# A change to a kernel

A Trainium2 kernel in raw Bass. Each change is traced through the code before it is run; then its result is given, and at the end why.

## The inputs

From the reference program:

~~~python
D_MODEL = 1024
BATCH = 1
SEQ = 256
DEPTH = 2
DEC_BATCH = 8
DEC_SEQ = 8
PAST_LEN = 2048
PAGE_SIZE = 128
BRANCH_W = D_MODEL
N_BRANCH = 3
D_FF = ((8 * D_MODEL // 3 + 127) // 128) * 128
CHUNK = 128
EPS = 1e-6
RET_HEADS = 8
RET_DK = BRANCH_W // RET_HEADS
RET_DV = BRANCH_W // RET_HEADS
RET_GN_EPS = 1e-5
ROPE_BASE = 10000.0
SSM_HEADDIM = 64
SSM_HEADS = BRANCH_W // SSM_HEADDIM
SSM_GROUPS = 2
SSM_STATE = 128
CONV_W = 4
CONV_DIM = BRANCH_W + 2 * SSM_GROUPS * SSM_STATE
RWKV_HEADDIM = 64
RWKV_HEADS = BRANCH_W // RWKV_HEADDIM
LORA_W = 64
LORA_A = 64
LORA_G = 128
RWKV_PROJ = 3 * BRANCH_W + LORA_W + LORA_A + LORA_G
RWKV_GN_EPS = 64e-5
N_MEM = 256
X_HEADS = 4
X_HEAD_DIM = D_MODEL // X_HEADS
RET_PROJ = 4 * BRANCH_W
SSM_PROJ = BRANCH_W + CONV_DIM + SSM_HEADS
GATE_PROJ = N_BRANCH * D_MODEL
PROJ = RET_PROJ + SSM_PROJ + RWKV_PROJ + GATE_PROJ
PROJ_SPLITS = [RET_PROJ, RET_PROJ + SSM_PROJ, RET_PROJ + SSM_PROJ + RWKV_PROJ]
~~~

The reference program's inputs, by name, type and shape:

~~~text
x_prompt: float32 [1, 256, 1024]
x_sample: float32 [8, 8, 1024]
mem_prompt: float32 [1, 256, 1024]
state_ret: float32 [2, 8, 8, 128, 128]
state_ssm: float32 [2, 8, 16, 64, 128]
state_conv: float32 [2, 8, 3, 1536]
state_rwkv: float32 [2, 8, 16, 64, 64]
state_shift: float32 [2, 8, 1, 3328]
cache_mem_k: float32 [2, 8, 256, 4, 256]
cache_mem_v: float32 [2, 8, 256, 4, 256]
ffa_norm: float32 [2, 1024]
ffa_w1: float32 [2, 1024, 2816]
ffa_w3: float32 [2, 1024, 2816]
ffa_w2: float32 [2, 2816, 1024]
mix_norm: float32 [2, 1024]
w_in: float32 [2, 1024, 13072]
ssm_conv_w: float32 [2, 4, 1536]
ssm_conv_b: float32 [2, 1536]
ssm_dt_bias: float32 [2, 16]
ssm_a_log: float32 [2, 16]
ssm_d: float32 [2, 16]
ssm_norm: float32 [2, 1024]
rwkv_mu: float32 [2, 3328]
rwkv_w0: float32 [2, 1024]
rwkv_w_w2: float32 [2, 64, 1024]
rwkv_a0: float32 [2, 1024]
rwkv_w_a2: float32 [2, 64, 1024]
rwkv_w_g2: float32 [2, 128, 1024]
rwkv_k_k: float32 [2, 1024]
rwkv_k_a: float32 [2, 1024]
rwkv_r_k: float32 [2, 16, 64]
rwkv_lnx_g: float32 [2, 1024]
rwkv_lnx_b: float32 [2, 1024]
w_branch: float32 [2, 3, 1024, 1024]
w_out: float32 [2, 1024, 1024]
xattn_norm: float32 [2, 1024]
mem_norm: float32 [2, 1024]
xattn_wq: float32 [2, 1024, 1024]
xattn_wk: float32 [2, 1024, 1024]
xattn_wv: float32 [2, 1024, 1024]
xattn_wo: float32 [2, 1024, 1024]
ffb_norm: float32 [2, 1024]
ffb_w1: float32 [2, 1024, 2816]
ffb_w3: float32 [2, 1024, 2816]
ffb_w2: float32 [2, 2816, 1024]
final_norm: float32 [1024]
~~~

## The kernel

This version passes the check below. Parts that the changes do not touch are left out, as marked.

~~~python
from contextlib import ExitStack, nullcontext
import math
import numpy as np
import concourse.bass as bass
from concourse import mybir
from concourse.alu_op_type import AluOpType as ALU
F32, F32R = mybir.dt.float32, mybir.dt.float32r
ACT = mybir.ActivationFunctionType
AX_X = mybir.AxisListType.X
P = 128
D = 1024
KT = D // P
L = 2
TP = 256
# ... lines 15 to 26 left out
NCH = TP // C64
LEVELS = 5
# ... lines 29 to 51 left out
AHEAD = 2
# ... lines 53 to 60 left out
RANK = {_p: _i for _i, _p in enumerate(SPLIT)}
# ... lines 62 to 67 left out
def constants():
# ... lines 69 to 81 left out
    two = lambda m: np.concatenate([m, m]).astype(np.float64)
    same = s // SL == t // SL
# ... lines 84 to 91 left out
    for m in range(LEVELS + 1):
# ... lines 93 to 150 left out
    def mark(self, ins, marks, name):
        value = marks.hit(name)
        ins.then_inc(marks.sem, 1)
        self.eng.wait_ge(marks.sem, value)
# ... lines 155 to 165 left out
GROUPS = (0, 1)
# ... lines 167 to 169 left out
def two_ahead(first, then, n):
    return [(first, 0), (first, 1)] + [s for b in range(n) for s in ((then, b), (first, b + 2)) if s[1] < n]
def levels_of(c):
    return list(range(1, (SLEVELS if c == NCH else LEVELS) + 1))
def rwkv_steps(engine):
    out = []
    for c in range(NCH + 1):
# ... lines 177 to 183 stand in the diff
        for m in levels_of(c):
            add(("ux", m), "P")
            add(("y", m), "V")
            add(("xy", m), "P")
            add(("x", m), "V")
# ... lines 189 to 198 stand in the diff
        out += two_ahead("only", "updated", KT)
    if engine == "P":
        out += [("update", p) for p in range(KT)]
    return out
def ssd_steps(engine):
    out = {"P": ["tok"], "V": ["x", "u", "dt", "small", "tok", (0, "cumd")], "A": ["e", "ln", "exps", "negated"]}[engine]
    for tb in range(3):
# ... lines 206 to 210 left out
        if engine == "V":
            out += [(tb, "tr"), (tb, "xw")] + [(tb, "score", q) for q in range(4)] + [(tb, "y")]
            out += [(tb, "state"), (tb + 1, "cumd")] if tb < 2 else []
# ... lines 214 to 219 left out
    if engine == "V":
        out += ["gate", ("updated", 0), ("updated", 1), ("only", 2), ("updated", 2), ("updated", 3), ("only", 3),
                "done"] + [("updated", t) for t in range(4, NS)]
# ... lines 223 to 225 left out
def ret_steps(engine):
# ... lines 227 to 230 left out
    steps = [(tb, q) for tb in range(3) for q in range(2)]
    for m in range(6):
        out += [(*steps[m], "score")]
        out += [(*steps[m - 1], "out")] if 0 < m < 5 else []
# ... lines 235 to 260 left out
def build(nc, ins, outs):
    with ExitStack() as ctx:
# ... lines 263 to 274 left out
        omu = ctx.enter_context(nc.sbuf_tensor("omu", [P, RT], F32))
# ... lines 276 to 278 left out
        pendt = ctx.enter_context(nc.sbuf_tensor("chunk_decay", [P, KT * (NCH + NS)], F32))
        gp = ctx.enter_context(nc.psum_tensor("gemm_banks", [P, RING, 512], F32))
        mp = ctx.enter_context(nc.psum_tensor("mixer_banks", [P, 4, 512], F32))
        def bank(k):
            return mp[:, k, :] if k < 4 else gp[:, k - 4, :]
# ... lines 284 to 312 left out
        def head_rows(hh):
            return slice(64 * hh, 64 * hh + 64)
# ... lines 315 to 353 left out
        R = Region()
        mixed = R(RT, T)
        S = split(flat(mixed)[:, 24 * T:24 * T + KT * C64], KT, C64)
        AR = R(KT, NCH + 1, 2, C64)
        assert R.at >= FF_END
        Bt = R(KT, T)
# ... lines 360 to 367 stand in the diff
        r0 = Region(R.at)
        LW, Aa, E, E3 = [r0(KT, T) for _ in range(4)]
        Xc, XTc, Yc, RBc, RKc, Vc, Gc, SAc, YS, Lc, LkTc, Ktok, Btok = [R(KT, C64) for _ in range(13)]
        GSc = Lc
        samples_xy = Region(R.at - 13 * KT * C64)
        Vx, SAx = samples_xy(2, NS, C64), samples_xy(2, NS, C64)
        assert R.at <= AW - KT * T and r0.at <= AW - KT * T
        rw_g = rc
        pend, pends = split(pendt[:, 0:KT * NCH], KT, NCH), split(pendt[:, KT * NCH:], KT, NS)
        rr, kk_, vv = mixed[:, 0:8], mixed[:, 8:16], mixed[:, 16:24]
        wdad, gd = mixed[:, 24], mixed[:, 25]
        hsrc, hsize = {"rw": Bt}, {"rw": C64, "ret": P}
        def sample_state(b):
            return AR[:, :, b // 2, b % 2]
# ... lines 382 to 447 left out
        final_root, final_inv, final_done = (sem(f"final_{n}") for n in ("root", "inv", "done"))
# ... lines 449 to 464 left out
        rw = {e: marks(f"rwkv_{n}", rwkv_steps(e)) for e, n in (("P", "products"), ("V", "vector"), ("A", "copies"))}
# ... lines 466 to 472 left out
        ss = {e: marks(f"ssd_{n}", ssd_steps(e)) for e, n in (("P", "products"), ("V", "vector"), ("A", "scalar"))}
        rt = {e: marks(f"ret_{n}", ret_steps(e)) for e, n in (("P", "products"), ("V", "vector"), ("A", "scalar"))}
        gate_open = marks("gate_sigmoids", [0, 1, 2])
        at = {e: marks(f"att_{n}", att_steps(e)) for e, n in (("P", "products"), ("V", "vector"), ("A", "scalar"))}
# ... lines 477 to 504 left out
        def _(sp):
            sp.dma_start(x, ins["x"]).then_inc(x_here, 16)
            sp.dma_start(const[:], ins["const"]).then_inc(x_here, 16)
            def load(layer, slot, src, at, wait):
# ... lines 509 to 511 left out
                sp.dma_start(ring[:, slot, 0:n], src[layer, at]).then_inc(w_here[slot], 16)
# ... lines 513 to 515 left out
            with sp.Fori(0, L) as layer:
                at8 = at2 = 0
                filled = []
                for name, count in SEGS:
                    src, at0 = (ins["w2"], at2) if name in ("ffa2", "ffb2") else (ins["w"], at8)
# ... lines 521 to 526 left out
                    done = 0
                    if b == 0:
                        for c in range(RING):
                            load(layer, c, src, c, None)
                        done = RING
# ... lines 532 to 560 left out
        def _(pool):
            def save(dst, src):
                pool.dma_start(dst, src).then_inc(dma["stored"][0], 16)
# ... lines 564 to 576 left out
            with pool.Fori(0, L) as l:
# ... lines 578 to 582 left out
                pool.memset(bd, 0.0).then_inc(blocks_zeroed, 1)
# ... lines 584 to 594 left out
                for g in GROUPS:
                    pool.wait_ge(rw["V"].sem, rw["V"].value[(NCH - 1, "done", g)])
# ... lines 597 to 599 left out
                pool.wait_ge(rw["V"].sem, rw["V"].value[("updated", KT - 1)])
# ... lines 601 to 610 left out
                pool.wait_ge(hn_v.sem, hn_v.value[("rw", "done")])
# ... lines 612 to 620 left out
                pool.wait_ge(ss["V"].sem, ss["V"].value[(1, "state")])
                n += save(outs["p_ssm"][l], sst)
                for t, b in enumerate(IN_PAIRS):
                    if t == NS // 2:
                        pool.wait_ge(ss["V"].sem, ss["V"].value["done"])
                        pool.dma_start(outs["ssd"], rb).then_inc(dma["ssd_stored"][0], 16)
                    pool.wait_ge(ss["V"].sem, ss["V"].value[("updated", t)])
# ... lines 628 to 635 left out
                pool.wait_ge(rt["V"].sem, rt["V"].value[(1, 1, "out")])
                n += save(outs["p_ret"][l], Sp)
                for j in range(4):
                    if j == 1:
                        for s in range(STAGES):
                            pool.wait_ge(fill_stored[s], 16 * (FILLED // STAGES))
                        pool.wait_ge(hn_v.sem, hn_v.value[("ret", "done")])
# ... lines 643 to 646 left out
                    pool.wait_ge(rt["V"].sem, rt["V"].value[("update", j)])
# ... lines 648 to 670 left out
                pool.wait_ge(at["P"].sem, at["P"].value[("v", 1)])
# ... lines 672 to 677 left out
                    pool.wait_ge(at["P"].sem, at["P"].value[("s", 2 * NX + b - 6)])
                    load_k(b)
                for b in (5, 6, 7):
                    pool.wait_ge(at["P"].sem, at["P"].value[("o", 2 * NX + b - 5)])
# ... lines 682 to 689 left out
        def _(pe):
            mm, tr = nc.tensor.matmul, nc.tensor.transpose
            def projection(seg, n=T, tag=None):
                b, count = BASE[seg], dict(SEGS)[seg]
                def chunk(s, c, first):
                    pe.wait_ge(weights_high, c + (RANK[b] + 1))
                    pe.wait_ge(psum_free, c + (b + 1))
                    slot, dst = (RANK[b] + s) % AHEAD, gp[:, s, 0:n]
# ... lines 698 to 752 left out
            def fill(seg, count):
                for c in range(filled[seg], filled[seg] + count):
# ... lines 755 to 762 left out
                    slot, dst = RANK[pos] % AHEAD, fill_bank(seg, c)
# ... lines 764 to 777 left out
            def second_ff(seg):
                b, g0 = BASE[seg], gate_base[seg]
                for c in range(FT):
# ... lines 781 to 783 left out
                    for j, i, k in here:
# ... lines 785 to 788 left out
                        dst, w = gp[:, i % RING, 0:T], slice(j * P, (j + 1) * P)
                        mm(dst, w_high[:, slot, w], act_high[:, k], start=(k == 0), stop=False)
                        mm(dst, w_high[:, slot, w], act_low[:, k], start=False, stop=False)
                    pe.wait_ge(weights_split, RANK[b] + c + 1)
                    for j, i, k in here:
                        dst, w = gp[:, i % RING, 0:T], slice(j * P, (j + 1) * P)
                        ins_ = mm(dst, w_low[:, slot, w], act_high[:, k], start=False, stop=(k == FT - 1))
# ... lines 796 to 802 left out
            def sums(marks_, name, table, src, n=T, waits=(), at_=0):
                for m, v in waits:
                    pe.wait_ge(m, v)
                for k in range(KT):
                    ins_ = mm(mp[:, at_, 0:n], table, src(k), start=(k == 0), stop=(k == KT - 1))
# ... lines 808 to 815 left out
            def need(m, name):
                pe.wait_ge(m.sem, m.value[name])
            def lora(i):
# ... lines 819 to 823 left out
                c = slice(i * P, (i + 1) * P)
# ... lines 825 to 836 left out
            def tile_sums(marks_, name, table, src):
                for k in range(5):
                    ins_ = mm(bank(k), table, flat(src)[:, 512 * k:512 * k + 512], start=True, stop=True)
                hit(ins_, marks_, name)
            def gate_chunks(start, end):
                for c in range(start, end):
# ... lines 843 to 845 left out
                    slot, dst = RANK[pos] % AHEAD, gate_bank(c)
                    for k in range(KT):
                        w = slice(k * P, (k + 1) * P)
                        mm(dst, w_high[:, slot, w], in_high[:, k], start=(k == 0), stop=False)
                        mm(dst, w_high[:, slot, w], in_low[:, k], start=False, stop=False)
                    pe.wait_ge(weights_split, RANK[pos] + 1)
                    for k in range(KT):
                        w = slice(k * P, (k + 1) * P)
                        ins_ = mm(dst, w_low[:, slot, w], in_high[:, k], start=False, stop=(k == KT - 1))
# ... lines 855 to 857 left out
            def headnorm(tag, src, sq, table):
                tile_sums(hn_p, (tag, "mean"), K(table), src)
# ... lines 860 to 862 left out
            def rwkv():
# ... lines 864 to 867 left out
                fill("fill_rwkv", PREP_FILLS - 2)
                need(pre_v, "done")
                V, A, M = rw["V"], rw["A"], rw["P"]
                i2 = K("ident2")
                def heads(dst, w, src, start=True, stop=True):
                    for hh in range(2):
# ... lines 874 to 879 stand in the diff
                        for p in range(4 * g, 4 * g + 4):
                            q = p - 4 * g
                            ins_ = f(p, q)
                        hit(ins_, M, (c, name, g))
                    def view(g, k, lo, n=C64):
# ... lines 885 to 917 stand in the diff
                            each_pair(g, ("xy", m), xy)
                    if c == NCH:
                        arrived(pe, layer, "rwkv_states_here")
                        for g in GROUPS:
                            need(V, (c, ("x", SLEVELS), g))
                            def read(p, q):
                                for b in SAMPLES:
                                    for hh in range(2):
                                        r_ = head_rows(hh)
                                        ins_ = mm(split(view(g, 2, 0, 128)[r_, q], 2, C64)[:, :, b * SL:(b + 1) * SL],
                                                  sample_state(b)[r_, p], AR[r_, p, c, :, b * SL:(b + 1) * SL],
# ... lines 929 to 959 stand in the diff
                    need(V, ("only", p))
                    if p >= 2:
                        need(V, ("updated", p - 2))
                    st = bank(1 + 4 * (p % 2))[:, 0:512]
                    mm(st, Ktokbd[:, p], Vx[:, p % 2].rearrange("p a b -> p (a b)"), start=True, stop=False)
                    hit(mm(st, Btokbd[:, p], SAx[:, p % 2].rearrange("p a b -> p (a b)"), start=False, stop=True),
                        M, ("update", p))
                need(V, ("updated", KT - 1))
                headnorm("rw", Bt, E, "bones")
                fill("fill_rwkv", 4)
                need(hn_v, ("rw", "tail"))
            def ssd():
                V, A, M = ss["V"], ss["A"], ss["P"]
                def turn(tb):
                    c0, n = TBS[tb]
                    tc = slice(c0, c0 + n)
# ... lines 976 to 988 left out
                def cum(tb, q):
                    c0, n = TBS[tb]
                    if q < 2:
                        need(V, (tb, "cumd"))
                        need(A, "negated") if tb == 0 else need(V, (tb - 1, "state"))
# ... lines 994 to 1008 left out
                def read(tb):
# ... lines 1010 to 1014 left out
                    for g in range(2):
# ... lines 1016 to 1018 left out
                        else:
                            for b in IN_PAIRS:
                                rows = slice(32 * (b // 4), 32 * (b // 4) + 32)
# ... lines 1022 to 1039 left out
                def sample_update(j):
# ... lines 1041 to 1045 left out
                    for g in range(2):
                        for h in range(2):
                            rows = slice(32 * h, 32 * h + 32)
# ... lines 1049 to 1091 left out
            def retention():
# ... lines 1093 to 1104 left out
                steps = [(tb, q) for tb in range(3) for q in range(2)]
# ... lines 1106 to 1115 left out
                def out(m):
# ... lines 1117 to 1121 left out
                    for j in range(4):
                        hd = 4 * q + j
                        o = bank(2 + m % 2)[:, j * n:(j + 1) * n]
                        vt = vtk[0:n, tb, hd * P:(hd + 1) * P]
# ... lines 1126 to 1238 left out
                for name, u in att_steps("P"):
# ... lines 1240 to 1274 left out
        def _(act_):
            A_ = Engine(act_, own_act)
            f = nc.scalar.activation
            def need(m, name):
                act_.wait_ge(m.sem, m.value[name])
# ... lines 1280 to 1282 left out
            def weights(i, unit, pos):
# ... lines 1284 to 1287 left out
                f(w_high[:, slot], ring[:, s, 0:D], ACT.Copy).then_inc(weights_high, 1)
# ... lines 1289 to 1311 left out
            def silus(seg):
                b, g0 = BASE[seg], gate_base[seg]
                def silu(i, c):
# ... lines 1315 to 1319 left out
                    f(act_high[:, i * 2 + c // 2, :], act[:, i * 2 + c // 2, :], ACT.Copy).then_inc(acts_high, 1)
# ... lines 1321 to 1337 left out
            def fill(seg, count):
                for c in range(filled[seg], filled[seg] + count):
# ... lines 1340 to 1343 left out
                    f(stage[:, i % STAGES], fill_bank(seg, c), ACT.Copy).then_inc(psum_free, 1)
                    weights(0, RING, pos + AHEAD)
                filled[seg] += count
            def rwkv_columns():
                b = BASE["rwkv"]
                nc.scalar.preload_act_table_set("sigmoid_and_others")
                def gates(i):
# ... lines 1351 to 1353 left out
                    A_(f(rw_g[:, i], bank(2)[:, 0:T], ACT.Copy))
                    A_.mark(f(gain[:, i], Aa[:, i], ACT.Identity, bias=one_less[:, i:i + 1], scale=PR("k_a", i)), lora_act, i)
                def keys(i):
                    act_.wait_ge(psum_free, RING + b + 3 + i)
                    A_(f(Bt[:, i], kk_[:, i], ACT.Copy, scale=PR("k_k", i)))
                    square = f(E3[:, i], kk_[:, i], ACT.Square, scale=PR("k_k", i))
                    A_.mark(square, pre_a, ("squares", i // 4)) if i % 4 == 3 else A_(square)
                for c in range(RT):
# ... lines 1362 to 1370 left out
                    if c == 16:
                        nc.scalar.preload_act_table_set("exp_and_others")
                        need(pre_v, "c")
                        A_.mark(f(E, LW, ACT.Exp, scale=-math.exp(-0.5)), pre_a, "e")
                    if c == 17:
                        A_.mark(f(LW, LW, ACT.Exp, scale=math.exp(-0.5)), pre_a, "e3")
                        nc.scalar.preload_act_table_set("natural_log")
                    if c == 19:
                        need(pre_v, ("kkmax", 1))
                        A_(f(E3, E3, ACT.Ln, scale=float(1 << 20)))
                    if c == 20:
                        nc.scalar.preload_act_table_set("exp_and_others")
                        A_.mark(f(E3, E3, ACT.Exp, bias=K("eps")[:, 3:4], scale=-0.5), pre_a, "norms")
# ... lines 1384 to 1386 left out
            def gate_copy(c):
# ... lines 1388 to 1390 left out
                f(gates[0][:, c], gate_bank(c), ACT.Copy).then_inc(psum_free, 1)
            def rw_headnorm(sq, root, eps):
# ... lines 1393 to 1397 left out
                (b0, b1), (r0_, r1_) = sum_spans(), spans(root)
                A_(f(r0_, b0, ACT.Ln, bias=eps, scale=1.0 / hsize["rw"]))
                A_(f(r1_, b1, ACT.Ln, bias=eps, scale=1.0 / hsize["rw"]))
                A_(f(b0, r0_, ACT.Exp, scale=-0.5))
                A_.mark(f(b1, r1_, ACT.Exp, scale=-0.5), hn_a, ("rw", "root"))
                fill("fill_rwkv", 4)
            def ret_headnorm(sq, root, eps):
# ... lines 1405 to 1414 left out
                (b0, b1), (r0_, r1_) = sum_spans(), spans(root)
                A_(f(r1_, b1, ACT.Ln, bias=eps, scale=1.0 / hsize["ret"]))
                A_.mark(f(r0_, b0, ACT.Ln, bias=eps, scale=1.0 / hsize["ret"]), hn_a, ("ret", "logs"))
                A_.mark(f(root, root, ACT.Exp, scale=-0.5), hn_a, ("ret", "root"))
# ... lines 1419 to 1422 left out
                    if c + 2 < KT + AHEAD:
                        gate_weights(c + 2)
            def rwkv():
                fill("fill_rwkv", PREP_FILLS - 4)
                need(pre_v, "done")
                act_.wait_ge(blocks_zeroed, 1)
# ... lines 1429 to 1461 stand in the diff
                b = BASE["ssm"]
                silus_at = {4: (0,), 5: (1, 2), 6: (3,), **{c: (c - 2,) for c in range(7, 13)}, 13: (11,)}
                silus_at[6] = (3, 4)
                silus_at[7] = (5,)
                for c in range(AHEAD):
                    weights(0, RING, b + AHEAD + c)
                need(hn_v, ("rw", "done"))
# ... lines 1469 to 1473 left out
                for c in range(1 + CB):
# ... lines 1475 to 1480 left out
                    else:
# ... lines 1482 to 1484 left out
                        A_(f(new_p[:, i], here[:, TP - 3:TP], ACT.Copy))
                        A_(f(new_s[:, i], in_samples(here)[:, :, SL - 3:SL], ACT.Copy))
                        A_.mark(f(filtered[:, i % 4], here[:, 0:T], ACT.Identity, bias=PR("conv_b", i), scale=PR("conv_w", 3 * CB + i)),
                                cv_first, i)
                    if c == 1:
                        need(V, "x")
                        f(dts[0:16, 4], dts[0:16, 3], ACT.Exp, scale=-1.0)
# ... lines 1492 to 1504 left out
            def ssd():
                V, A, M = ss["V"], ss["A"], ss["P"]
                need(cv_v, CB - 1)
                A_.mark(f(cumd[32:48], each(K("ident", 32, 48)[:, 32:48], P), ACT.Copy, scale=-1.0), A, "negated")
                fill("fill_ssd", 1)
                for tb, (c0, n) in enumerate(TBS):
                    fill("fill_ssd", 1)
                    for q in range(4):
                        if q == 2:
                            need(V, (tb, "tr"))
                            A_.mark(f(btok[0:n], bank(2)[0:n, 0:2 * P].rearrange("p (a b) -> p a b", b=P), ACT.Copy), A, (tb, "tr"))
# ... lines 1516 to 1519 left out
                        A_(f(s, here, ACT.Relu, scale=-1.0))
                        A_.mark(f(s, s, ACT.Exp, scale=-1.0), A, (tb, "exp", q))
# ... lines 1522 to 1533 left out
            def retention():
# ... lines 1535 to 1538 left out
                for tb, (c0, n) in enumerate(TBS):
                    need(M, ("tr", tb))
                    A_(f(vtk[0:n, tb, 0:512], bank(6)[0:n, 0:512], ACT.Copy))
                    A_.mark(f(vtk[0:n, tb, 512:1024], bank(7)[0:n, 0:512], ACT.Copy), A, ("tr", tb))
# ... lines 1543 to 1545 left out
            def attention():
                V, A, M = at["V"], at["A"], at["P"]
                for name, u in att_steps("A"):
                    if name == "v":
                        need(M, ("v", u))
                        A_(f(vtok[:, u, 0:512], bank(0)[:, 0:512], ACT.Copy))
                        A_.mark(f(vtok[:, u, 512:1024], bank(1)[:, 0:512], ACT.Copy), A, ("v", u))
# ... lines 1553 to 1622 left out
            f(nroot, mp[:, 0, 0:T], ACT.Ln, bias=K("eps")[:, 0:1], scale=1.0 / D).then_inc(final_root, 1)
            act_.wait_ge(final_root, 1)
            f(ninv, nroot, ACT.Exp, scale=-0.5).then_inc(final_inv, 1)
        @block.vector
        def _(dve):
            V_ = Engine(dve, own_dve)
            tt, ts, stt = nc.vector.tensor_tensor, nc.vector.tensor_scalar, nc.vector.scalar_tensor_tensor
            copy = nc.vector.tensor_copy
            def need(m, name):
                dve.wait_ge(m.sem, m.value[name])
# ... lines 1633 to 1660 left out
            def evacuate(seg, body, step=1, count=None, start=0, split_chunk=weights):
# ... lines 1662 to 1664 left out
                def work(i, c):
                    dve.wait_ge(chunk_done, i * RING + (b + c + step))
                    body((b + c) % RING, i * (RING // step) + c // step).then_inc(psum_free, step)
# ... lines 1668 to 1711 left out
            def rotate(s, i):
                cur, dst, swapped = gp[:, s, 0:T], qkvg[:, i, :], turned[:, s % 2]
# ... lines 1714 to 1717 left out
            def mix_tokens(s, i):
                dst, mu, om = mixed[:, i, :], PR("mu", i), omu[:, i:i + 1]
                cur = gp[:, s, 0:T]
                V_(ts(dst, cur, om, None, ALU.mult))
                V_(stt(dst[:, 1:TP], cur[:, 0:TP - 1], mu, dst[:, 1:TP], ALU.mult, ALU.add))
                d2, c2 = (v[:, TP:T].rearrange("p (b t) -> p b t", t=SL) for v in (dst, cur))
                V_(stt(d2[:, :, 1:SL], c2[:, :, 0:SL - 1], mu, d2[:, :, 1:SL], ALU.mult, ALU.add))
                V_(stt(d2[:, :, 0], c2[:, :, 0], om, sh_in[:, i, :], ALU.mult, ALU.add))
                return ts(sh_out[:, i, :], cur[:, TP - 1:T:SL], 1.0, None, ALU.mult)
# ... lines 1727 to 1741 left out
            def centre(tag, src, n):
                need(hn_p, (tag, "mean"))
                (b0, b1), (v0, v1) = sum_spans(), spans(src)
                V_(stt(v0, b0, -1.0 / n, v0, ALU.mult, ALU.add))
                V_.mark(stt(v1, b1, -1.0 / n, v1, ALU.mult, ALU.add), hn_v, (tag, "centred"))
            def prepare_rwkv(c):
                (b0, b1), (r0_, r1_), (v0, v1) = sum_spans(), spans(rr), spans(vv)
                if c in (16, 18):
                    half = (c - 16) // 2
                    need(pre_p, ("kkss", half))
                    V_.mark(ts(E3[:, 4 * half:4 * half + 4], mp[:, 0:4, 0:T], 1e-24, None, ALU.max), pre_v, ("kkmax", half))
                if c == 16:
                    need(pre_a, ("squares", 1))
                    V_(tt(kk_, kk_, gain, ALU.mult))
                if c == 17:
                    need(pre_a, "e")
                    V_(tt(AR[:, :, :, 1], chunks64(rr), chunks64(E), ALU.mult))
# ... lines 1759 to 1761 left out
                if c == 21:
                    need(pre_a, "norms")
                    V_(tt(Bt, Bt, E3, ALU.mult))
                if c == 22:
                    for i in range(KT):
                        ins_ = stt(E3[:, i], rr[:, i], PR("r_k", i), kk_[:, i], ALU.mult, ALU.mult)
                        V_(ins_) if i < KT - 1 else V_.mark(ins_, pre_v, "rk")
                if c == 23:
                    ar0, kkc, ec = AR[:, :, 0:NCH, 0], chunks64(Bt[:, :, 0:TP]), chunks64(E[:, :, 0:TP])
                    V_(tt(ar0[:, :, :, 1:C64], kkc[:, :, :, 1:C64], ec[:, :, :, 0:C64 - 1], ALU.mult))
                    V_(copy(ar0[:, :, :, 0], kkc[:, :, :, 0]))
                    V_(copy(pend, ec[:, :, :, C64 - 1]))
                if c == 24:
                    ar0 = AR[:, :, NCH, 0].rearrange("p a (b t) -> p a b t", t=SL)
                    kkc, ec = (v[:, :, TP:T].rearrange("p a (b t) -> p a b t", t=SL) for v in (Bt, E))
                    V_(tt(ar0[:, :, :, 1:SL], kkc[:, :, :, 1:SL], ec[:, :, :, 0:SL - 1], ALU.mult))
                    V_(copy(ar0[:, :, :, 0], kkc[:, :, :, 0]))
                    V_(copy(pends, ec[:, :, :, SL - 1]))
                    V_(tt(kk_, kk_, LW, ALU.mult))
                if c == RT - 1:
                    V_.mark(tt(Bt, Bt, Aa, ALU.mult), pre_v, "mixed")
                    need(pre_p, "rks")
                    V_(tt(r0_, b0, v0, ALU.mult))
                    V_.mark(tt(r1_, b1, v1, ALU.mult), pre_v, "bonus")
                    arrived(dve, layer, "x_stored")
                    arrived(dve, layer, "shift_stored")
            def rwkv():
                V, A, M = rw["V"], rw["A"], rw["P"]
                V_.mark(nc.vector.memset(S, 0.0), pre_v, "done")
                for i in range(KT):
                    V_(stt(rr[:, i], rr[:, i], PR("lnx_b", i), rw_g[:, i], ALU.add, ALU.mult))
                for i in range(KT):
                    V_(ts(rw_g[:, i], rw_g[:, i], PR("lnx_g", i), None, ALU.mult))
                dve.wait_ge(blocks_zeroed, 1)
                for c in range(NCH + 1):
                    tc = slice(c * C64, (c + 1) * C64)
                    pre = "s_" if c == NCH else ""
                    lv = levels_of(c)
                    def bv(g, k, lo, n=C64):
                        return bank(4 * g + k)[:, lo:lo + 4 * n].rearrange("p (a b) -> p a b", b=n)
                    def start_x(g):
                        gs = slice(4 * g, 4 * g + 4)
                        need(M, (c, "products", g))
                        V_(tt(Xc[:, gs], bv(g, 0, 0, 128)[:, :, 0:64], rep(K("nm0"), 4), ALU.mult))
                        V_(tt(Lc[:, gs], bv(g, 2, 0), rep(K(pre + "lo"), 4), ALU.mult))
                        V_.mark(tt(Xc[:, gs], Xc[:, gs], rep(K("ident2"), 4), ALU.add), V, (c, "masked", g))
# ... lines 1808 to 1814 stand in the diff
                        V_(tt(RBc[:, gs], bv(g, 0, 0, 128)[:, :, 64:128], rep(K(pre + "nupi"), 4), ALU.mult))
                    def mask_rk(g):
                        gs = slice(4 * g, 4 * g + 4)
                        V_(tt(RKc[:, gs], bv(g, 1, 0, 128)[:, :, 64:128], rep(K(pre + "upi"), 4), ALU.mult))
                    def mask_lk(g):
                        gs = slice(4 * g, 4 * g + 4)
                        V_(tt(LkTc[:, gs], bv(g, 1, 0, 128)[:, :, 0:64], rep(K(pre + "up"), 4), ALU.mult))
                    def y(m, g):
                        gs = slice(4 * g, 4 * g + 4)
                        need(M, (c, ("ux", m), g))
                        V_.mark(tt(Yc[:, gs], bv(g, 3, 0), rep(K(f"nm{m}"), 4), ALU.mult), V, (c, ("y", m), g))
                    def x(m, g):
                        gs = slice(4 * g, 4 * g + 4)
                        need(M, (c, ("xy", m), g))
                        if m < lv[-1]:
                            V_(tt(XTc[:, gs], XTc[:, gs], bv(g, 2, 256), ALU.add))
# ... lines 1831 to 1839 stand in the diff
                    y(1, 1)
# ... lines 1841 to 1857 stand in the diff
                        x(4, 1)
                        y(5, 0)
                        y(5, 1)
# ... lines 1861 to 1866 stand in the diff
                        for g in GROUPS:
                            need(M, (c, "read", g))
                            rd = bv(g, 2, 0, 128)
                            V_(copy(YS[:, 4 * g:4 * g + 4], rd[:, :, 64:128]))
# ... lines 1871 to 1894 stand in the diff
                    need(M, ("update", p))
                    sp_ = AR[:, p, 0:NCH].rearrange("p a b c -> p (a b) c")
                    V_(tt(sp_, sp_, bank(1 + 4 * (p % 2)).rearrange("p (a b) -> p a b", b=C64), ALU.add))
                    V_.mark(tt(sp_, sp_, each(pends[:, p], C64), ALU.mult), V, ("updated", p))
                    if p + 2 < KT:
                        only(p + 2)
                centre("rw", Bt, C64)
                need(hn_a, ("rw", "sq"))
                V_(tt(LW, Bt, rw_g, ALU.mult))
                need(hn_a, ("rw", "root"))
                (b0, b1), (v0, v1) = sum_spans(), spans(LW)
                V_.mark(tt(v1, b1, v1, ALU.mult), hn_v, ("rw", "tail"))
                V_(tt(v0, b0, v0, ALU.mult))
                V_.mark(tt(rc, LW, rr, ALU.add), hn_v, ("rw", "done"))
# ... lines 1909 to 1928 left out
            def ssm_columns():
# ... lines 1930 to 1936 left out
                V_(ts(D_(2), D_(1), 0.0, None, ALU.max))
                V_(ts(D_(3), D_(1), -1.0, None, ALU.mult))
# ... lines 1939 to 1941 left out
                V_.mark(ts(D_(5), D_(4), 1.0, None, ALU.add), V, "u")
                convolve(1)
                need(A, "ln")
                V_(ts(D_(5), D_(5), 1.0, 1e-30, ALU.subtract, ALU.add))
# ... lines 1946 to 1950 left out
                V_(ts(D_(2), D_(1), dts[0:16, 9, 0:1], -1.0, ALU.mult, ALU.mult))
# ... lines 1952 to 1958 left out
                V_(copy(one_cum[32:48], D_(0)))
# ... lines 1960 to 1969 left out
            def ssd():
# ... lines 1971 to 1978 left out
                def only(j):
                    if j >= 2:
                        need(M, ("update", j - 2))
                    V_.mark(ts(bm[0:64, j % 2], btok[0:64], K("own4", 0, 64)[:, j:j + 1], None, ALU.mult), V, ("only", j))
# ... lines 1983 to 2059 left out
            def retention():
# ... lines 2061 to 2074 left out
                steps = [(tb, q) for tb in range(3) for q in range(2)]
# ... lines 2076 to 2084 left out
                def out(m):
# ... lines 2086 to 2094 left out
                    st = bank(4 + m % 2)[:, 0:4 * P].rearrange("p (a b) -> p a b", b=P)
# ... lines 2096 to 2167 left out
                for name, u in att_steps("V"):
# ... lines 2169 to 2252 left out
def kernel(**inputs):
# ... lines 2254 to 2271 left out
    for name in ("ffa_norm", "mix_norm", "xattn_norm", "ffb_norm", "mem_norm", "ssm_norm", "k_k", "k_a", "r_k",
                 "lnx_g", "lnx_b", "w0", "a0", "mu", "conv_w", "conv_b", "final_norm", "ssm_d"):
        a, n = PF[name]
        src = {"final_norm": lambda: np.tile(g["final_norm"][None], (L, 1)),
# ... lines 2276 to 2305 left out
    ins = {k[3:]: nc.dram_tensor(k, v.shape, F32, kind="ExternalInput").ap() for k, v in arrays.items()}
# ... lines 2307 to 2323 left out
~~~

## The check

Each version is built for the chip and then run in the instruction-level simulator with its race detector on. The run must end, and the outputs must be finite and agree with the reference within bounds. A version can fail by a data race, a semaphore race, a deadlock, NaN or inf, wrong values, a read of memory that it has not written, or a refusal by the build. The simulator fills memory that was never written with NaN and refuses most reads of bytes that still belong to an earlier tile. The race detector takes semaphore waits and drains, with what follows from them, as order. Queue order serves between TensorE's matmuls and transposes, except in the row-tile case below; on another engine it does not order a compute instruction's write after an earlier compute instruction's read, whatever the distance. It also counts as data races, when nothing orders them, two engines on one PSUM bank and 32-partition quadrant, reads included; two matmuls from different row tiles of one tiling mode into one bank and quadrant; and two Pool instructions in which different Q7 cores both read or both write the same 16 partitions, the cores being counted from each operand's start partition. A wait on an engine's compute instruction covers its earlier compute instructions. Most reads of SBUF or PSUM bytes last written under another tensor's name are refused, padding included.

## Change 1, to the kernel above

~~~diff
--- before.py
+++ after.py
@@ -177,7 +177,6 @@
         def add(name, eng):
             if eng == engine:
                 out.extend((c, name, g) for g in GROUPS)
-        add("diagonals", "A")
         add("products", "P")
         add("masked", "V")
         add("tokens", "A")
@@ -189,10 +188,11 @@
         if c == NCH:
             add("read", "P")
             add("reads", "V")
+        add("early", "A")
         add("rhs", "P")
         add("g", "V")
         add("solve", "P")
-        add("sa", "V")
+        add("sa", "A")
         add("out", "P")
         add("done", "V")
     if engine == "V":
@@ -360,8 +360,7 @@
         bd = R(3, KT, 2 * C64)
         assert R.at + FT * T <= X0
         act_high = nc.alloc_sbuf_tensor_at("act_high", [P, FT, T], F32R, offset=arena_at + 4 * R.at)
-        Bbd, Kbd, Ktokbd = [bd[:, k] for k in range(3)]
-        Btokbd = Kbd
+        Btokbd, Ktokbd = bd[:, 0], bd[:, 2]
         lora_w = split(arena[:, RT * T:RT * T + 2 * D], 2, D)
         gain = split(arena[:, RT * T + 2 * D:RT * T + 2 * D + KT * T], KT, T)
         assert RT * T + 2 * D + KT * T <= RT * T + KT * (NCH + 1) * 2 * C64
@@ -874,6 +873,11 @@
                         r_ = head_rows(hh)
                         ins_ = mm(dst[r_], w[r_], src[r_], start=start, stop=stop)
                     return ins_
+                def crossed(dst, w, src):
+                    for hh in range(2):
+                        r_ = head_rows(hh)
+                        ins_ = mm(dst[head_rows(1 - hh)], w[r_], src[r_], start=True, stop=True)
+                    return ins_
                 for c in range(NCH + 1):
                     tc = slice(c * C64, (c + 1) * C64)
                     def each_pair(g, name, f):
@@ -885,33 +889,47 @@
                         return bank(4 * g + k)[:, lo:lo + 4 * n].rearrange("p (a b) -> p a b", b=n)
                     for g in GROUPS:
                         if c:
-                            need(V, (c - 1, "sa", g))
+                            need(A, (c - 1, "sa", g))
                         elif g:
                             fill_evacuated("fill_rwkv")
                         for q in range(4):
                             p = 4 * g + q
                             heads(view(g, 2, 0)[:, q], AR[:, p, c, 0], Bt[:, p, tc])
-                            heads(view(g, 3, 0)[:, q], Bt[:, p, tc], i2)
-                            heads(view(g, 2, 256)[:, q], vv[:, p, tc], i2)
-                            heads(view(g, 3, 256)[:, q], kk_[:, p, tc], i2)
-                        need(A, (c, "diagonals", g))
+                            crossed(view(g, 3, 0)[:, q], vv[:, p, tc], i2)
+                            heads(view(g, 2, 256)[:, q], Bt[:, p, tc], i2)
+                            crossed(view(g, 3, 256)[:, q], kk_[:, p, tc], i2)
                         if c:
                             need(V, (c - 1, "done", g))
                         def products(p, q):
                             ar = AR[:, p, c].rearrange("p a b -> p (a b)")
-                            mm(view(g, 0, 0, 128)[:, q], Bbd[:, p], ar, start=True, stop=True)
-                            return mm(view(g, 1, 0, 128)[:, q], Kbd[:, p], ar, start=True, stop=True)
+                            heads(view(g, 0, 0, 128)[:, q], Bt[:, p, tc], ar)
+                            return crossed(view(g, 1, 0, 128)[:, q], kk_[:, p, tc], ar)
                         each_pair(g, "products", products)
+                    def early(g, p, q, steps):
+                        for step in steps:
+                            if step == "g":
+                                ins_ = crossed(view(g, 3, 256)[:, q], LkTc[:, p], Vc[:, p])
+                            if step == "y":
+                                ins_ = crossed(view(g, 1, 0)[:, q], Vc[:, p], RKc[:, p])
+                            if step == "state":
+                                ins_ = crossed(view(g, 0, 0)[:, q], Ktok[:, p], Vc[:, p])
+                        return ins_
                     for m in levels_of(c):
                         for g in GROUPS:
                             if m == 1:
                                 need(A, (c, "tokens", g))
+                            if (m, g) == (5, 0):
+                                need(A, (c, "early", 0))
                             need(V, (c, "masked", g) if m == 1 else (c, ("x", m - 1), g))
                             each_pair(g, ("ux", m), lambda p, q: heads(view(g, 3, 0)[:, q], Lc[:, p], Xc[:, p]))
                         for g in GROUPS:
                             need(V, (c, ("y", m), g))
                             def xy(p, q):
                                 ins_ = heads(view(g, 2, 0)[:, q], XTc[:, p], Yc[:, p])
+                                if (m, g) == (4, 0):
+                                    early(g, p, q, ("g", "y"))
+                                if (m, g) == (5, 1):
+                                    ins_ = early(g, p, q, ("g", "y"))
                                 if m < levels_of(c)[-1]:
                                     ins_ = heads(view(g, 2, 256)[:, q], Yc[:, p], XTc[:, p])
                                 return ins_
@@ -929,31 +947,35 @@
                                                   start=True, stop=True)
                                 return ins_
                             each_pair(g, "read", read)
+                    if c == NCH:
+                        for g in GROUPS:
+                            need(V, (c, "reads", g))
+                            for q in range(4):
+                                early(g, 4 * g + q, q, ("g", "y"))
                     for g in GROUPS:
-                        need(V, (c, "reads", g) if c == NCH else (c, ("x", LEVELS), g))
+                        if c < NCH:
+                            need(V, (c, ("x", LEVELS), g))
+                            need(A, (c, "early", g))
                         def rhs(p, q):
                             d = view(g, 3, 0)[:, q]
                             if c == NCH:
-                                heads(d, GSc[:, p], i2, stop=False)
-                            else:
-                                heads(d, AR[:, p, c, 0], S[:, p], stop=False)
-                            return heads(d, LkTc[:, p], Vc[:, p], start=False)
+                                return heads(d, GSc[:, p], i2)
+                            ins_ = heads(d, AR[:, p, c, 0], S[:, p])
+                            early(g, p, q, ("state",))
+                            return ins_
                         each_pair(g, "rhs", rhs)
                     for g in GROUPS:
                         need(V, (c, "g", g))
                         each_pair(g, "solve", lambda p, q: heads(view(g, 2, 0)[:, q], Xc[:, p], Gc[:, p]))
                     for g in GROUPS:
-                        need(V, (c, "sa", g))
+                        need(A, (c, "sa", g))
                         def out(p, q):
-                            y = view(g, 0, 0)[:, q]
+                            y = view(g, 1, 256)[:, q]
                             if c < NCH:
                                 heads(y, S[:, p], AR[:, p, c, 1], stop=False)
-                            heads(y, Vc[:, p], RKc[:, p], start=(c == NCH), stop=False)
-                            ins_ = heads(y, SAc[:, p], RBc[:, p], start=False)
+                            ins_ = heads(y, SAc[:, p], RBc[:, p], start=(c == NCH))
                             if c < NCH:
-                                st = view(g, 1, 0)[:, q]
-                                heads(st, Ktok[:, p], Vc[:, p], stop=False)
-                                ins_ = heads(st, Btok[:, p], SAc[:, p], start=False)
+                                ins_ = heads(view(g, 0, 256)[:, q], Btok[:, p], SAc[:, p])
                             return ins_
                         each_pair(g, "out", out)
                 for p in range(KT):
@@ -1429,33 +1451,33 @@
                 V, A, M = rw["V"], rw["A"], rw["P"]
                 for c in range(NCH + 1):
                     tc = slice(c * C64, (c + 1) * C64)
-                    def halves(dst, src, g, marked=None, scale=1.0):
-                        for hh in range(2):
-                            r_ = slice(64 * hh, 64 * hh + 64)
-                            ins_ = f(dst[r_, 4 * g:4 * g + 4, r_], src[r_], ACT.Copy, scale=scale)
-                            if marked and hh:
-                                A_.mark(ins_, A, marked)
-                            else:
-                                A_(ins_)
-                    for g in GROUPS:
-                        if c:
-                            need(M, (c - 1, "products", g))
-                        gs = slice(4 * g, 4 * g + 4)
-                        halves(Bbd, Bt[:, gs, tc], g)
-                        halves(Kbd, kk_[:, gs, tc], g, (c, "diagonals", g))
                     if c == 0:
                         fill("fill_rwkv", 4)
                     for g in GROUPS:
                         need(M, (c, "products", g))
                         gs = slice(4 * g, 4 * g + 4)
                         b3 = bank(4 * g + 3)
-                        kt, bt = (b3[:, a:a + 256].rearrange("p (a b) -> p a b", b=64) for a in (256, 0))
+                        vt, kt = (b3[:, a:a + 256].rearrange("p (a b) -> p a b", b=64) for a in (0, 256))
+                        A_(f(Vc[:, gs], vt, ACT.Copy))
                         if c < NCH:
-                            A_(f(Ktok[:, gs], kt, ACT.Copy))
-                            A_.mark(f(Btok[:, gs], bt, ACT.Copy, scale=-1.0), A, (c, "tokens", g))
+                            A_.mark(f(Ktok[:, gs], kt, ACT.Copy), A, (c, "tokens", g))
                         else:
-                            halves(Ktokbd, kt, g)
-                            halves(Btokbd, bt, g, (c, "tokens", g), scale=-1.0)
+                            A_(f(Ktokbd[0:64, gs, 64:128], kt[0:64], ACT.Copy))
+                            A_.mark(f(Ktokbd[64:128, gs, 0:64], kt[64:128], ACT.Copy), A, (c, "tokens", g))
+                    for g in GROUPS:
+                        gs = slice(4 * g, 4 * g + 4)
+                        b3, b1 = (bank(4 * g + k)[:, a:a + 256].rearrange("p (a b) -> p a b", b=64) for k, a in ((3, 256), (1, 0)))
+                        if c < NCH:
+                            need(M, (c, ("xy", 4 + g), g))
+                            A_(f(Gc[:, gs], b3, ACT.Copy))
+                            A_.mark(f(Bt[:, gs, tc], b1, ACT.Copy), A, (c, "early", g))
+                        else:
+                            need(M, (c, "rhs", g))
+                            A_.mark(f(Gc[:, gs], b3, ACT.Copy), A, (c, "early", g))
+                    for g in GROUPS:
+                        need(M, (c, "solve", g))
+                        sa = bank(4 * g + 2)[:, 0:256].rearrange("p (a b) -> p a b", b=64)
+                        A_.mark(f(SAc[:, 4 * g:4 * g + 4], sa, ACT.Copy), A, (c, "sa", g))
                 rw_headnorm(E, E3, K("eps")[:, 2:3])
             def ssm_columns():
                 V, A = ss["V"], ss["A"]
@@ -1808,7 +1830,13 @@
                     def start_xt(g):
                         gs = slice(4 * g, 4 * g + 4)
                         V_(tt(XTc[:, gs], bv(g, 2, 0), rep(K("nm0t"), 4), ALU.mult))
-                        V_(copy(Vc[:, gs], bv(g, 2, 256)))
+                        bt = bv(g, 2, 256)
+                        if c < NCH:
+                            V_(ts(Btok[:, gs], bt, -1.0, None, ALU.mult))
+                        else:
+                            for hh in range(2):
+                                r_ = head_rows(hh)
+                                V_(ts(Btokbd[r_, gs, r_], bt[r_], -1.0, None, ALU.mult))
                         V_(tt(XTc[:, gs], XTc[:, gs], rep(K("ident2"), 4), ALU.add))
                     def mask_rb(g):
                         gs = slice(4 * g, 4 * g + 4)
@@ -1831,9 +1859,6 @@
                         V_.mark(tt(Xc[:, gs], Xc[:, gs], bv(g, 2, 0), ALU.add), V, (c, ("x", m), g))
                     start_x(0)
                     start_xt(0)
-                    mask_rb(0)
-                    mask_rk(0)
-                    mask_lk(0)
                     start_x(1)
                     y(1, 0)
                     start_xt(1)
@@ -1841,17 +1866,20 @@
                     x(1, 0)
                     x(1, 1)
                     y(2, 0)
+                    mask_rb(0)
                     y(2, 1)
-                    mask_rb(1)
+                    mask_rk(0)
                     x(2, 0)
                     x(2, 1)
                     if c < NCH:
                         y(3, 0)
+                        mask_lk(0)
                         y(3, 1)
-                        mask_rk(1)
+                        mask_rb(1)
                         x(3, 0)
                         x(3, 1)
                         y(4, 0)
+                        mask_rk(1)
                         y(4, 1)
                         mask_lk(1)
                         x(4, 0)
@@ -1861,6 +1889,8 @@
                         x(5, 0)
                         x(5, 1)
                     else:
+                        mask_lk(0)
+                        mask_rb(1)
                         mask_rk(1)
                         mask_lk(1)
                     if c == NCH:
@@ -1871,24 +1901,28 @@
                             V_.mark(copy(GSc[:, 4 * g:4 * g + 4], rd[:, :, 0:64]), V, (c, "reads", g))
                     for g in GROUPS:
                         need(M, (c, "rhs", g))
-                        V_.mark(copy(Gc[:, 4 * g:4 * g + 4], bv(g, 3, 0)), V, (c, "g", g))
-                    for g in GROUPS:
-                        need(M, (c, "solve", g))
-                        V_.mark(copy(SAc[:, 4 * g:4 * g + 4], bv(g, 2, 0)), V, (c, "sa", g))
+                        need(A, (c, "early", g))
+                        V_.mark(tt(Gc[:, 4 * g:4 * g + 4], Gc[:, 4 * g:4 * g + 4], bv(g, 3, 0), ALU.add), V, (c, "g", g))
+                    if c == NCH:
+                        for g in GROUPS:
+                            gs = slice(4 * g, 4 * g + 4)
+                            V_(tt(YS[:, gs], YS[:, gs], bv(g, 1, 0), ALU.add))
                     for g in GROUPS:
                         gs = slice(4 * g, 4 * g + 4)
                         need(M, (c, "out", g))
                         if c < NCH:
-                            V_(copy(Bt[:, gs, tc], bv(g, 0, 0)))
-                            V_(tt(S[:, gs], S[:, gs], bv(g, 1, 0), ALU.add))
+                            V_(tt(S[:, gs], S[:, gs], bv(g, 0, 256), ALU.add))
+                            V_(tt(Bt[:, gs, tc], Bt[:, gs, tc], bv(g, 1, 256), ALU.add))
+                            V_(tt(S[:, gs], S[:, gs], bv(g, 0, 0), ALU.add))
                             V_.mark(tt(S[:, gs], S[:, gs], each(pend[:, gs, c], C64), ALU.mult), V, (c, "done", g))
                         else:
-                            V_.mark(tt(Bt[:, gs, tc], YS[:, gs], bv(g, 0, 0), ALU.add), V, (c, "done", g))
+                            V_.mark(tt(Bt[:, gs, tc], YS[:, gs], bv(g, 1, 256), ALU.add), V, (c, "done", g))
                 def only(p):
                     if p >= 2:
                         need(M, ("update", p - 2))
                     V_(tt(Vx[:, p % 2], rep(Vc[:, p], NS), each(K("seqcol"), C64), ALU.mult))
                     V_.mark(tt(SAx[:, p % 2], rep(SAc[:, p], NS), each(K("seqcol"), C64), ALU.mult), V, ("only", p))
+                need(A, (NCH, "sa", GROUPS[-1]))
                 only(0)
                 only(1)
                 for p in range(KT):
~~~

### Trace

1. The hunks in order.
 - Step lists: A loses "diagonals" and gains "early" and "sa"; V loses "sa".
 - Buffers: Bbd and Kbd go; Btokbd is bd[:,0] and Ktokbd is bd[:,2].
 - PE helper: `crossed` multiplies rows hh into output rows 1-hh.
 - PE opening: the wait becomes A (c-1,"sa",g). v and k tokens go crossed into group bank 3, b tokens into bank 2 at 256, products by `heads` into bank 0 and `crossed` into bank 1.
 - PE `early`: bank 3 at 256, bank 1 at 0, bank 0 at 0.
 - PE tail: c == NCH early products, rhs, solve, out into bank 1 at 256 and bank 0 at 256.
 - ScalarE: Vc, Ktok/Ktokbd, Gc, Bt and SAc copies.
 - VectorE: Btok/Btokbd, reordered masks, adds into Gc, YS, S and Bt, and a final need for A sa.

2. Do the lists agree with the marks? For c < NCH, A marks tokens 0,1, early 0,1, sa 0,1, as the list has it. For c == NCH = 4 the order is the same. V marks masked, y/x, reads (at c = 4), g, done. No V (.., "sa", ..) wait remains in the printed lines. This closes.

3. Is there a cycle? At c = 0, A early 0 waits M ("xy",4) group 0, which PE issues before `need(A, (c, "early", 0))` at (5,0). Early 1 waits xy(5,1), and rhs 1 waits early 1. At c = 4, A early waits M rhs, and PE's rhs has no wait on early; V's g waits both. Solve waits V g, A sa waits solve, out waits A sa. There is no cycle.

4. Are the crossed layouts consistent? Vc and Ktok hold head 1 on rows 0:64 and head 0 on rows 64:128. `crossed(..., Ktok, Vc)` returns each head to its own rows. LkTc and RKc come from bank 1, also crossed, so g and y products return to natural rows. Ktokbd[0:64, .., 64:128] puts head 1's tokens in head 1's columns, and Btokbd stays diagonal. The zeros in their other blocks are from `pool.memset(bd, 0.0)`, with A waiting `blocks_zeroed` and V too. Values and initialisation close.

5. Row tiles, tokens and products, c = 0 to 3. `heads` uses row tile 0 into quadrants 0,1 and row tile 64 into quadrants 2,3; `crossed` does the reverse. So a bank that gets both forms needs a wait or an explicit drain between them. Bank 3 gets crossed tokens, then heads ux(1). Ux(1) waits A tokens, which waits M products, issued after the crossed tokens. Bank 2 is only heads, bank 0 heads, bank 1 crossed. Closed.

6. Early, c < NCH. Group 0 at (4,0): bank 3 had heads ux(4,0); V y(4,0) waited for it and PE waits that y. The next heads into bank 3, ux(5,0), waits A early 0, which waits M xy(4,0). Its hit is on the later `heads(view(g, 2, 256)...)` and covers the earlier matmuls. Group 1 at (5,1): y(5,1) covers ux(5,1), and rhs waits early 1. Bank 1's readers mask_rk(1) and mask_lk(1) precede y(5,1) on V. The V-side reads also close for group 0, since mask_lk(0) precedes y(3,1).

7. State, c < NCH. Crossed state goes to bank 0, whose heads products ended long before by M products. Heads out into bank 0 at 256 waits A sa, then M solve, issued after state. Bank 1 out at 256 is ordered in the same way after the crossed y. V done reads banks 0 and 1 after M out, and the next products wait V done. Bank 3's next crossed tokens wait A (c-1,"sa",g), behind solve and so behind rhs and V g. Closed.

8. ScalarE writes. Vc at c+1 follows M products of c+1, behind every PE reader of Vc at c. SAc follows solve of the new chunk, behind the previous out. Gc early follows xy of the chunk, behind the previous solve. Bt[:, gs, tc] is overwritten after its products, and V adds to it after need of A early. Closed.

9. Chunk 4, bank 3, by hand. After the reads:
 `for g in GROUPS: need(V, (c, "reads", g))`, then `early(g, 4 * g + q, q, ("g", "y"))`.
 Group 1's last "g" product is crossed into bank 7: row tile 64 into quadrants 0,1 and row tile 0 into quadrants 2,3. Next comes rhs: `if c < NCH:` guards both waits, so at c = 4 none is made. `return heads(d, GSc[:, p], i2)` writes bank 3 or 7 at 0: row tile 0 into quadrants 0,1. Does the wait on V (4,"reads",1) between early(0) and rhs(0) help? V marks it after M (4,"read",1), issued before either early, so it shows nothing about early(0). For group 1 no wait stands between at all. The different columns do not help: the Trainium skill's PSUM page says different row tiles may not access one bank at the same time, with software to order them, and that such writes into one bank and quadrant raise the collision error. Queue order does not serve across row tiles. This is an unordered pair on every schedule.

10. Chunk 4, bank 1. V, after both g marks, runs `V_(tt(YS[:, gs], YS[:, gs], bv(g, 1, 0), ALU.add))`, reading banks 1 and 5. PE out writes `view(g, 1, 256)`, the same banks, after only `need(A, (c, "sa", g))`. A sa 0 waits M solve 0, which waits V (4,"g",0), marked before the YS adds. Nothing PE waits for comes after those adds. So a VectorE read and a TensorE write of one bank and quadrant are unordered. The PSUM page's rule is by bank and quadrant, not address, so columns 0 and 256 do not separate them. This is a second race, met after the first.

11. Remaining places. The final `need(A, (NCH, "sa", GROUPS[-1]))` orders SAc for `only`; Vc is covered because A's tokens precede it. The update at p = 0 uses bank 1 after V only 0, which follows V done. Operands are legal: ScalarE and VectorE read PSUM, each V tt has one PSUM input, and no space grows.

12. Weighing. Values, lists and chunks 0 to 3 close. Chunk 4 in layer 0 carries two unordered PSUM pairs: crossed early against heads rhs in banks 3 and 7, certain by missing waits, and then the YS read against out in banks 1 and 5. Neither makes a wait circular or leaves memory unwritten. The forecast is a data race on a PSUM bank.

Verdict before the run: it fails with a data race (chance of passing: 4 in 100).

### Result

The version failed with a data race.

~~~text
PsumBankConflict: PSUM bank conflict (core 0): PE WRITE(mixer_banks) and the earlier PE WRITE(mixer_banks) both use PSUM bank 7, partitions 0-31, and nothing orders them: the earlier instruction is PE instruction #4731 and engine PE is only synchronized with PE instructions through #4717. PSUM collision: two Tensor Engine matmuls from different row tiles (stationary operands at SBUF partitions 64 and 0, tiling mode 64x64) write the same PSUM bank quadrant (partitions 0-63 and 0-63) without ordering. The PE array runs different row tiles of one tiling mode concurrently; on trn2 this is NRT error 1004 (PSUM_COLLISION) at 4 or more fp32 columns per matmul and silently wrong sums at 1-2 columns.
Prior Instruction I-6237 :  PE Matmult out=[dt.float32@mixer_banks_set+1984:[[2048, 64], [1, 64]]] in=[dt.float32@arena_set+2258752:[[34952, 64], [1, 64]], dt.float32@arena_set+2261312:[[34952, 64], [1, 64]]] start_tensor_calc=True stop_tensor_calc=True tile_size=(64, 64) tile_position=(64, 0) 
Current Instruction I-6257 :  PE Matmult out=[dt.float32@mixer_banks_set+1536:[[2048, 64], [1, 64]]] in=[dt.float32@const_set+128:[[3440, 64], [1, 64]], dt.float32@arena_set+23680:[[34952, 64], [1, 64]]] start_tensor_calc=True stop_tensor_calc=True tile_size=(64, 64) tile_position=(0, 0) 
~~~

## Trying a fix

Step 9 found this fault. PE #4731 is the last crossed "g" product of chunk 4, from row tile 64 into bank 7; the current instruction is the `i2` rhs from row tile 0, with PE synchronized only through #4717. The repair here supplies a mark and a wait; step 10's YS read is mended too.

~~~diff
--- before.py
+++ after.py
@@ -189,4 +189,5 @@
             add("read", "P")
             add("reads", "V")
+            add("late", "P")
         add("early", "A")
         add("rhs", "P")
@@ -951,10 +952,9 @@
                         for g in GROUPS:
                             need(V, (c, "reads", g))
-                            for q in range(4):
-                                early(g, 4 * g + q, q, ("g", "y"))
+                            each_pair(g, "late", lambda p, q: early(g, p, q, ("g", "y")))
                     for g in GROUPS:
                         if c < NCH:
                             need(V, (c, ("x", LEVELS), g))
-                            need(A, (c, "early", g))
+                        need(A, (c, "early", g))
                         def rhs(p, q):
                             d = view(g, 3, 0)[:, q]
@@ -1473,5 +1473,5 @@
                             A_.mark(f(Bt[:, gs, tc], b1, ACT.Copy), A, (c, "early", g))
                         else:
-                            need(M, (c, "rhs", g))
+                            need(M, (c, "late", g))
                             A_.mark(f(Gc[:, gs], b3, ACT.Copy), A, (c, "early", g))
                     for g in GROUPS:
@@ -1903,9 +1903,8 @@
                         need(M, (c, "rhs", g))
                         need(A, (c, "early", g))
-                        V_.mark(tt(Gc[:, 4 * g:4 * g + 4], Gc[:, 4 * g:4 * g + 4], bv(g, 3, 0), ALU.add), V, (c, "g", g))
-                    if c == NCH:
-                        for g in GROUPS:
-                            gs = slice(4 * g, 4 * g + 4)
+                        gs = slice(4 * g, 4 * g + 4)
+                        if c == NCH:
                             V_(tt(YS[:, gs], YS[:, gs], bv(g, 1, 0), ALU.add))
+                        V_.mark(tt(Gc[:, gs], Gc[:, gs], bv(g, 3, 0), ALU.add), V, (c, "g", g))
                     for g in GROUPS:
                         gs = slice(4 * g, 4 * g + 4)
~~~

PE marks "late" after each group's crossed products, ScalarE copies Gc behind it, and rhs waits for "early", so banks 3 and 7 are ordered. The YS adds precede the "g" marks, which solve, "sa" and out follow, so banks 1 and 5 are ordered. No wait turns circular: "late" needs only "reads". The new risks are two more PE marks per layer and a hidden fault in left-out lines; neither looks likely. Chance of passing: 85 in 100.

The patched version passed the check.

The run confirms that the patch cures the reported fault; it was not run on a chip. The YS move, mending the race of step 10, was not tested alone. In chunk 4 each group's rhs now waits for ScalarE's `Gc` copy of that group, where the copy waited for rhs before, and solve waits for the YS add. The cause's "last crossed "g" product of chunk 4" is wrong: offset 1984 = 3·512 + 256 + 3·64 in `mixer_banks` is group 0's last, while group 1's follow. The message's bank 7 is therefore the code's `bank(3)`, not `bank(7)`.

## Why change 1 failed

The deciding rule is on the PSUM page of the Trainium skill: different row tiles may not write one bank at once, and software must order them. In chunks below NCH the "g" products in `bank(3)` and `bank(7)` were protected by waits on A "early", before ux(5) for group 0 and before rhs for group 1. Before the change, `heads` wrote both terms of rhs, so each quadrant kept one row tile. No wait or drain holds the two matmuls apart on a chip either: if they overlap there, at 64 columns the page gives error 1004. Actual overlap on silicon was not run.

The trace in hindsight. The forecast was right, and for the reported cause. Step 9 decided it: it found the waits missing at c = 4 and showed that V (4,"reads",1) proves nothing about the group 0 early products, which is the pair the message names.

Step 10's second race, the YS add against out, follows from the printed waits, but the failing run stopped before it could show. The patched version does not have it: each add precedes its group's g mark, through which out waits by way of solve and A sa. The failing run settles that queue order did not excuse the row-tile pair. The passing run agrees with what steps 2 to 8 and 11 closed, but does not test the race of step 10.

To carry over. When a matmul is changed to send row tile hh to the other output half, look in every branch, the special last chunk included, for a completion wait, direct or through other engines, or an explicit drain, between it and each matmul of the same tiling mode from another row tile into the same PSUM bank and quadrant, whatever the columns.
